# A change to a kernel

A Trainium2 kernel in Tile. Each change is traced through the code before it is run; then its result is given, and at the end why.

## The inputs

From the reference program:

~~~python
D_MODEL = 1024
BATCH = 1
SEQ = 256
DEPTH = 2
GRID_W = 64
CTX_LEN = 256
FOURIER_WIDTH = 256
FOURIER_GROUPS = 4
FOURIER_GROUP_DIM = FOURIER_WIDTH // FOURIER_GROUPS
ATTN_WIDTH = D_MODEL - FOURIER_WIDTH
DIFF_HEAD_DIM = 64
DIFF_HEADS = ATTN_WIDTH // (2 * DIFF_HEAD_DIM)
DIFF_SUBHEADS = 2 * DIFF_HEADS
DIFF_V_DIM = 2 * DIFF_HEAD_DIM
MIX_WIDTH = FOURIER_WIDTH + ATTN_WIDTH
IN_WIDTH = FOURIER_WIDTH + 3 * ATTN_WIDTH
Q_OFF = FOURIER_WIDTH
K_OFF = FOURIER_WIDTH + ATTN_WIDTH
V_OFF = FOURIER_WIDTH + 2 * ATTN_WIDTH
Q_BLOCK = 128
ROPE_BASE = 10000.0
ROPE_AXIS_DIM = DIFF_HEAD_DIM // 2
N_EXPERTS = 16
N_GROUPS = 4
EXPERTS_PER_GROUP = N_EXPERTS // N_GROUPS
TOP_K = 2
D_EXPERT = D_MODEL // 2
ALPHA = (2 * DEPTH) ** 0.25
BETA = (8 * DEPTH) ** -0.25
LN_EPS = 1e-5
kernel_name = "hybrid_fourier_diffattn_grouped_moe_dit"
_drawn_inputs = setup_inputs
def setup_inputs(seed: int = 0) -> dict:
    key = jax.random.key(seed)
    ks = jax.random.split(key, 20)
    def n(k, shape, s):
        return jax.random.normal(k, shape, jnp.float32) * s
    C = FOURIER_GROUP_DIM
    return {
        "x": n(ks[0], (BATCH, SEQ, D_MODEL), 1.0),
        "c": n(ks[1], (BATCH, D_MODEL), 1.0),
        "ctx": n(ks[2], (BATCH, CTX_LEN, D_MODEL), 1.0),
        "c_ctx": n(ks[3], (D_MODEL,), 1.0),
        "w_mod": n(ks[4], (DEPTH, D_MODEL, 6 * D_MODEL), D_MODEL ** -0.5),
        "b_mod": n(ks[5], (DEPTH, 6 * D_MODEL), 0.02),
        "w_in": n(ks[6], (DEPTH, D_MODEL, IN_WIDTH), D_MODEL ** -0.5),
        "w_fourier": n(ks[7], (DEPTH, FOURIER_GROUPS, C, C), C ** -0.5),
        "lam_qk": n(ks[8], (DEPTH, 4, DIFF_HEAD_DIM), 0.1),
        "subln_g": 1.0 + n(ks[9], (DEPTH, DIFF_V_DIM), 0.02),
        "w_out": n(ks[10], (DEPTH, MIX_WIDTH, D_MODEL), MIX_WIDTH ** -0.5 * BETA),
        "ln_attn_g": 1.0 + n(ks[11], (DEPTH, D_MODEL), 0.02),
        "ln_attn_b": n(ks[12], (DEPTH, D_MODEL), 0.02),
        "ln_ffn_g": 1.0 + n(ks[13], (DEPTH, D_MODEL), 0.02),
        "ln_ffn_b": n(ks[14], (DEPTH, D_MODEL), 0.02),
        "w_router": n(ks[15], (D_MODEL, N_EXPERTS), D_MODEL ** -0.5),
        "router_bias": n(ks[16], (N_EXPERTS,), 0.01),
        "w_gate": n(ks[17], (DEPTH, N_EXPERTS, D_MODEL, D_EXPERT), D_MODEL ** -0.5),
        "w_up": n(ks[18], (DEPTH, N_EXPERTS, D_MODEL, D_EXPERT), D_MODEL ** -0.5),
        "w_down": n(ks[19], (DEPTH, N_EXPERTS, D_EXPERT, D_MODEL), D_EXPERT ** -0.5 * BETA),
    }
def setup_inputs(seed=0):
    import zlib
    import numpy as np
    out = dict(_drawn_inputs(seed))
    spreads = {}
    factors = {'lam_qk': 3.328, 'subln_g': 5.919}
    for name, (base, spread) in spreads.items():
        noise = np.random.default_rng([zlib.crc32(name.encode()), seed]).standard_normal(out[name].shape)
        drawn = base * np.exp(spread * noise) if base else spread * noise
        out[name] = __import__('jax').numpy.asarray(drawn.astype(out[name].dtype))
    for name, factor in factors.items():
        out[name] = (out[name] * factor).astype(out[name].dtype)
    return out
~~~

## The kernel

This version passes the check below. Parts that the changes do not touch are left out, as marked.

~~~python
import math
from contextlib import ExitStack
import numpy as np
import concourse.bacc as bacc
import concourse.bass as bass
import concourse.tile as tile
from concourse import mybir
from concourse._compat import with_exitstack
from concourse.bass_utils import run_bass_kernel_spmd
F32 = mybir.dt.float32
F32R = mybir.dt.float32r
BF16 = mybir.dt.bfloat16
I32 = mybir.dt.int32
AF = mybir.ActivationFunctionType
ALU = mybir.AluOpType
AX = mybir.AxisListType.X
P = 128
D = 1024
SEQ = 256
CTX = 256
DEPTH = 2
HEADS = 6
HD = 64
AW = 768
FW = 256
INW = FW + 3 * AW
NE = 16
KS = [3, 5]
# ... lines 29 to 37 stand in the diff
FE = 512
ALPHA = (2 * DEPTH) ** 0.25
EPS = 1e-5
BIG = float(1 << 20)
NEG = -3.0e38
SWAP = [(i + 16) % 32 for i in range(32)]
@with_exitstack
def tile_dit(ctx: ExitStack, tc: tile.TileContext, a: dict, out: bass.AP):
    nc = tc.nc
    big = ctx.enter_context(tc.tile_pool(name="big", bufs=1))
    cst = ctx.enter_context(tc.tile_pool(name="cst", bufs=1))
    wp = ctx.enter_context(tc.tile_pool(name="wp", bufs=3))
    t2p = ctx.enter_context(tc.tile_pool(name="t2p", bufs=6))
    sm = ctx.enter_context(tc.tile_pool(name="sm", bufs=2))
    ps = ctx.enter_context(tc.tile_pool(name="ps", bufs=2, space=bass.MemoryType.PSUM))
    def slot(tag, name, shape=None, dt=F32):
        return big.tile(shape or [P, 4096], dt, name=name, tag=tag)
    def t2(name, shape=None, dt=F32):
        return t2p.tile(shape or [P, 512], dt, name=name, tag="t2")
    def pm(name):
        return ps.tile([P, 2, 512], F32, name=name, tag="m")
    def pt(name, shape=None):
        return ps.tile(shape or [P, 4, P], F32, name=name, tag="t")
    def py(name, shape=None):
        return ps.tile(shape or [P, 512], F32, name=name, tag="y")
    V, S, G, T = nc.vector, nc.scalar, nc.gpsimd, nc.tensor
    ident = cst.tile([P, P], F32, name="ident")
    nc.sync.dma_start(ident, a["c_ident"])
    cin = t2("cin", [8, 2, P])
    nc.sync.dma_start(cin[:, 0], a["c"].rearrange("o (j p) -> (o j) p", p=P))
    nc.sync.dma_start(cin[:, 1], a["c_ctx"].rearrange("(j p) -> j p", p=P))
    xres = slot("X", "xres", [P, 4, D])
    def load_x(t):
        src = a["ctx"] if t < 2 else a["x"]
        nc.sync.dma_start(xres[:, t], src[0, (t % 2) * P:(t % 2 + 1) * P, :])
# ... lines 73 to 76 left out
    cps = pt("cps")
    for s in range(2):
        T.transpose(cps[:, s, 0:8], cin[:, s], ident[0:8, 0:8])
    S.activation(cs[:, :, 1], cps[:, 0, 0:8], AF.Silu)
    S.activation(cs[:, :, 0], cps[:, 1, 0:8], AF.Silu)
    mrow = [tc.dram_tile([2, 6 * D], F32, name=f"mrow{l}") for l in range(DEPTH)]
# ... lines 83 to 101 left out
    def load_mod(l, q, i, tag, after=None):
        src = a["w_mod"][l, :, 2048 * q:2048 * (q + 1)].rearrange("(j p) n -> p j n", p=P)[:, 2 * i:2 * i + 2, :]
        if isinstance(tag, list):
            ws = [slot(k, f"wm{l}{q}{i}{k}", [P, 2048]) for k in tag]
            for jj, w in enumerate(ws):
# ... lines 107 to 118 left out
    def mod_tiles(l, q, tags):
        def bias():
            bt = t2(f"bt{l}{q}")
# ... lines 122 to 130 left out
        acc = (py if l else pt)(f"mod{l}{q}", [P, 512])
        for i in range(4):
            w = wmod.pop((l, q, i)) if (l, q, i) in wmod else load_mod(l, q, i, tags[i % len(tags)])
            for jj in range(2):
                j = 2 * i + jj
                for g in range(4):
                    mm_ = T.matmul(acc[32 * g:32 * g + 32, :], cs[:, j, :], w[jj][:, 512 * g:512 * g + 512],
                                   start=j == 0, stop=j == 7, tile_position=(0, 32 * g)).ins
                    if late and not first:
                        first.append(mm_)
                        behind(mm_, lnm[1], True)
# ... lines 142 to 145 left out
        ev = t2(f"ev{l}{q}")
        V.tensor_tensor(ev, acc, bt, op=ALU.add)
        if q == 2:
            V.tensor_scalar(ev[0:64], ev[0:64], 1.0, None, op0=ALU.add)
        if q == 0:
            tp = pt(f"modtp{l}")
            for c in range(4):
                T.transpose(tp[:, c], ev[:, c * P:(c + 1) * P], ident)
# ... lines 154 to 156 left out
        else:
            for s in range(2):
                nc.scalar.dma_start(
                    mrow[l][s, 2048 * q:2048 * (q + 1)].rearrange("(g n) -> g n", n=512), ev[s:128:32, :])
# ... lines 161 to 163 left out
    iq = ident.rearrange("p (v q r) -> p v q r", v=2, q=2)
# ... lines 165 to 171 left out
    def first_bias(hf):
        bt = t2(f"btf{hf}")
# ... lines 174 to 178 left out
    def first_half(hf, ws, bt):
        acc = pt(f"modf{hf}", [P, 512])
        for i in range(2):
            for jj in range(0, 4, 2):
                for v in range(2):
                    for odd in range(2):
                        r = 32 * (2 * v + odd)
                        j = 4 * i + jj + odd
                        T.matmul(acc[r:r + 32, :], cs[:, j, :], ws[i][:, jj + odd, v],
                                 start=j < 2, stop=j > 5, tile_position=(0, r))
            yield
        ev = t2(f"evf{hf}")
        V.tensor_tensor(ev, acc, bt, op=ALU.add)
        tp = pt(f"modtpf{hf}", [P, 4, 4])
# ... lines 193 to 197 left out
    def run_all(g):
        for _ in g:
            pass
    def bcast_rows(dst, src):
        for k in range(dst.shape[1]):
            nc.scalar.dma_start(dst[:, k], src[k:k + 1].to_broadcast([P, src.shape[1]]))
    def spread_rows(dst, src):
        nc.scalar.dma_start(dst[0:1], src.unsqueeze(0))
# ... lines 206 to 210 left out
    LO, HI = slice(0, SPL), slice(SPL, D)
    def cut(n):
        return slice(0, n), slice(n, D)
# ... lines 214 to 222 left out
    def ln_stats(src, nm, eng=V):
# ... lines 224 to 230 left out
        if eng is G:
# ... lines 232 to 237 left out
        return S.activation(dst, src, AF.Identity, bias=mv[:, 3:4], scale=mv[:, 2:3]).ins
    def split(raw, nm, place=None):
        if place is None:
            wh = wp.tile([P] + list(raw.shape[1:]), F32R, name="wh" + nm, tag="wh")
            wl = wp.tile([P] + list(raw.shape[1:]), F32R, name="wl" + nm, tag="wl")
        else:
            wh, wl = (place[:, v].rearrange("p (j n) -> p j n", j=raw.shape[1]) for v in range(2))
        S.activation(wh, raw, AF.Copy)
        V.tensor_tensor(wl, raw, wh.bitcast(F32), op=ALU.subtract)
        return wh, wl
    def mm3(o, xh, xl, wh, wl, start, stop):
        T.matmul(o, xh, wh, start=start, stop=False)
        T.matmul(o, xl, wh, start=False, stop=False)
        return T.matmul(o, xh, wl, start=False, stop=stop).ins
# ... lines 252 to 254 left out
    nall = [z[:, t] for z in (slot(k, "n" + k, [P, 2, D]) for k in ("QA", "QB")) for t in range(2)]
# ... lines 256 to 265 left out
    for t in range(4):
        mv = ln_stats(xres[:, t], f"a0{t}")
        ln_apply(nall[t], xres[:, t], mv)
        for hf in range(2):
            tp = pt(f"ntp0{t}{hf}")
            for c in range(4):
                j = 4 * hf + c
                T.transpose(tp[:, c], nall[t][:, j * P:(j + 1) * P], ident)
            if hf:
                V.tensor_copy(nT[:, 4 * hf:4 * hf + 4, t * P:(t + 1) * P], tp)
            else:
                S.activation(nT[:, 4 * hf:4 * hf + 4, t * P:(t + 1) * P], tp, AF.Copy)
# ... lines 278 to 289 left out
    nc.sync.dma_start(rbias, a["router_bias"].rearrange("(o e) -> o e", o=1).to_broadcast([P, NE]))
    rt0 = t2("rt0", [P, 2, P])
# ... lines 292 to 298 left out
    iota1 = cst.tile([P, P], BF16, name="iota1")
    G.tensor_copy(iota1, rt0[:, 1])
    info = cst.tile([P, KS[0] + 2, 4, 6], BF16, name="info")
    for c in range(2):
        G.tensor_copy(info[:, :, :, 3 * c], rtab[:, 32:33].unsqueeze(2).to_broadcast([P, KS[0] + 2, 4]))
        G.tensor_copy(info[:, :, :, 3 * c + 1], rtab[:, 40:44].unsqueeze(1).to_broadcast([P, KS[0] + 2, 4]))
# ... lines 305 to 309 left out
    held, copy, one, expert = rtab[:, 72:74], rtab[:, 74:75], rtab[:, 75:76], rtab[:, 76:77]
    steps64, copies = rtab[:, 80:88], rtab[:, 88:96]
    scal = []
    def head_scalars():
        for l in range(DEPTH):
            lam_init = 0.8 - 0.6 * math.exp(-0.3 * l)
            lqt = t2(f"lqt{l}", [P, 4, HD])
            nc.sync.dma_start(lqt, a["lam_qk"][l:l + 1].to_broadcast([P, 4, HD]))
            lpr = t2(f"lpr{l}", [P, 2, HD])
# ... lines 319 to 327 left out
    def attention_phase(l, combine=None, rtags=None):
# ... lines 329 to 333 left out
        def act_first(jq):
            js = slice(2 * jq, 2 * jq + 2)
# ... lines 336 to 343 left out
            S.activation(hh_[:, js], nT[:, js], AF.Copy)
# ... lines 345 to 347 left out
        def act_tile(t):
            s = t // 2
            comb = combine(t)
            while True:
                with ExitStack() as st:
                    for ins in lead if t < 2 else ():
                        st.enter_context(tc.issue_after(ins))
                    if next(comb, 0) == 0:
                        break
                yield
            mv = ln_stats(xres[:, t], f"a{l}{t}")
            n = xres[:, t] if t < 2 else wp.tile([P, D], F32, name=f"n{l}{t}", tag="wl")
            ln_apply(n, xres[:, t], mv)
# ... lines 361 to 363 left out
            for hf in range(2):
                tp = pt(f"ntp{l}{t}{hf}")
                for c in range(4):
                    j = 4 * hf + c
                    turned[0] = T.transpose(tp[:, c], n[:, j * P:(j + 1) * P], ident).ins
                full = t2(f"nf{l}{t}{hf}", [P, 4, P])
                for c in range(4):
                    j = 4 * hf + c
                    if hf or t != 2:
                        S.activation(full[:, c], tp[:, c], AF.Identity, scale=modT[l][:, 1, j, s:s + 1],
                                     bias=modT[l][:, 0, j, s:s + 1])
                    else:
                        V.tensor_scalar(full[:, c], tp[:, c], modT[l][:, 1, j, s:s + 1],
# ... lines 377 to 379 left out
                c1 = S.activation(dh, full, AF.Copy).ins
                c2 = V.tensor_tensor(dl, full, dh.bitcast(F32), op=ALU.subtract).ins
# ... lines 382 to 389 left out
        else:
# ... lines 391 to 399 left out
            for _ in zip(*first):
# ... lines 401 to 420 left out
        def rope(dst, lat, nm):
            w = t2("rp" + nm, [P, 2, SEQ])
# ... lines 423 to 444 left out
        def proj(ti):
# ... lines 446 to 451 left out
            while len(banks) < min(4, len(jobs)):
                m = pm(f"pj{l}{ti}{len(banks)}")
                banks += [m[:, 0], m[:, 1]]
            while len(banks) < len(jobs):
                banks.append(py(f"pjy{l}{ti}{len(banks)}"))
            for jq in range(4):
                wh, wl = split(w[:, 2 * jq:2 * jq + 2], f"i{l}{ti}{jq}")
                for bi, (kind, c, nn, ix) in enumerate(jobs):
                    o = banks[bi]
                    for jj in range(2):
                        j = 2 * jq + jj
                        st, sp = j == 0, j == 7
                        cc = slice(c - c0, c - c0 + nn)
                        if kind in "uv":
                            tk = slice(ix * P, ix * P + P)
                            mm3(o[:, 0:nn], hh_[:, j, tk], hl_[:, j, tk], wh[:, jj, cc], wl[:, jj, cc], st, sp)
                        else:
                            tk = slice(256, 512) if (last and kind == "q") else slice(0, 512)
                            turned[0] = mm3(o[:, tk], wh[:, jj, cc], wl[:, jj, cc], hh_[:, j, tk], hl_[:, j, tk],
# ... lines 471 to 481 left out
            for bi, (kind, c, nn, ix) in enumerate(jobs):
# ... lines 483 to 549 left out
        for _ in mods:
# ... lines 551 to 557 left out
                wraw[i] = wp.tile([P, 2, 512], F32, name=f"wor{l}{i}", tag="wl")
# ... lines 559 to 630 left out
        def weighted(t, h, e, mx, ob, ssq):
# ... lines 632 to 636 left out
            at = t2("at" + nm, [P, 4, P])
# ... lines 638 to 662 left out
        NT = len(lt)
# ... lines 664 to 685 left out
        def out_tile(t):
            fast = t == order[-1]
            dst = otb[fast]
            yp = [py(f"yo{l}{t}{b}") for b in range(2)]
# ... lines 690 to 733 left out
            n = wp.tile([P, D], F32, name=f"h2{l}{t}", tag="wl")
# ... lines 735 to 745 left out
                hp = wp.tile([P, D], F32, name=f"hp{l}{t}", tag="wl")
# ... lines 747 to 856 left out
        V.tensor_tensor(sel, sc, rbias.unsqueeze(1).to_broadcast([P, NT, NE]), op=ALU.add)
# ... lines 858 to 882 left out
        V.tensor_tensor(o1, s4, bc4(v1, n4), op=ALU.is_equal)
        V.tensor_tensor(v2, v2, v3, op=ALU.max)
        V.tensor_tensor(o1, o1, desc4.unsqueeze(1).to_broadcast([P, n4, 4]), op=ALU.mult)
        V.tensor_tensor(gs_, v1, v2, op=ALU.add)
        V.tensor_reduce(m1, o1, axis=AX, op=ALU.max)
        gv = gs_.rearrange("p (t g) -> p t g", g=4)
        V.tensor_reduce(mg, gv, axis=AX, op=ALU.max)
        V.tensor_tensor(o1, o1, bc4(m1, n4), op=ALU.is_equal)
        V.tensor_tensor(gsel, gv, bc4(mg, NT), op=ALU.is_equal)
        V.scalar_tensor_tensor(s2, o1, NEG, s4, op0=ALU.mult, op1=ALU.add)
        V.tensor_tensor(gsel, gsel, desc4.unsqueeze(1).to_broadcast([P, NT, 4]), op=ALU.mult)
        V.tensor_tensor(o2, s2, bc4(v2, n4), op=ALU.is_equal)
        V.tensor_reduce(mg, gsel, axis=AX, op=ALU.max)
        V.tensor_tensor(o2, o2, desc4.unsqueeze(1).to_broadcast([P, n4, 4]), op=ALU.mult)
        V.tensor_tensor(gsel, gsel, bc4(mg, NT), op=ALU.is_equal)
        V.tensor_reduce(m1, o2, axis=AX, op=ALU.max)
        gb = gsel.rearrange("p t g -> p (t g)").unsqueeze(2).to_broadcast([P, n4, 4])
        V.tensor_tensor(o1, o1, gb, op=ALU.mult)
        V.tensor_tensor(o2, o2, bc4(m1, n4), op=ALU.is_equal)
        V.tensor_tensor(o2, o2, gb, op=ALU.mult)
        ok1, ok2 = (o.rearrange("p (t g) i -> p t (g i)", g=4) for o in (o1, o2))
        ob = sm.tile([P, 4, NE], BF16, name=f"ob{l}", tag="r_ob", bufs=1)[:, 0:NT]
        V.tensor_tensor(ob, ok1, ok2, op=ALU.add)
# ... lines 906 to 934 left out
        nm = nbig + n["M"] + MORE[l]
# ... lines 936 to 941 left out
    def slots(l, NT, rt, pl):
# ... lines 943 to 965 left out
                    V.tensor_scalar(c, rest, float(P) if k == "X" else 0.0, None, op0=ALU.is_gt)
# ... lines 967 to 982 left out
                    V.tensor_scalar(b, b, float(pl["nm"]), None, op0=ALU.add)
# ... lines 984 to 1032 left out
        def rank(s, t):
            return rp[:, t, s:s + 1] if s < ks else rw[:, 0, t, ENTRY[s - ks]:ENTRY[s - ks] + 1]
# ... lines 1035 to 1045 left out
    def weight_ring(l, parts, other):
        ring = {"halves": parts, "i": 0, "n": 0}
        places = {}
# ... lines 1049 to 1075 left out
    HALF = [slice(512 * hf, 512 * hf + 512) for hf in range(2)]
# ... lines 1077 to 1082 left out
    def products(half_weight, weight, place):
        acs = {}
        def gate_up(parts, x, wg, wu, nm, by_row=None):
# ... lines 1086 to 1097 left out
        def silu(nm, i, n, gu):
            sg = t2(f"sg{nm}{i}")
# ... lines 1100 to 1102 left out
        def gate_up_split(x, wg, wu, nm, by_row):
            gu = pm("gu" + nm)
            for i, wt in enumerate((wg, wu)):
                w = weight(wt, f"w{i}{nm}")
                for jq in range(4):
                    wh, wl = split(w[jq // 2][:, 2 * (jq % 2):2 * (jq % 2) + 2], f"{i}{nm}{jq}", place())
                    for jj in range(2):
                        j = 2 * jq + jj
                        mm3(gu[:, i], *x(j), wh[:, jj], wl[:, jj], j == 0, j == 7)
# ... lines 1112 to 1116 left out
        def gate_up_pairs(parts, x, wg, wu, nm, by_row):
            gus = [pm(f"gu{nm}0")]
            w = [[None, None], [None, None]]
            for h in range(2):
                for i, wt in enumerate((wg, wu)):
# ... lines 1122 to 1125 left out
            def pair(k, j):
                n, gu = parts[k], gus[k]
                for i, r in enumerate((64, 0)):
                    for c in range(0, 64, n):
                        m = 8 * n
                        T.matmul(gu[r + c:r + c + n, 0, 0:m], x[k](j), row(i, j)[:, m * (c // n):m * (c // n + 1)],
                                 start=j == 0, stop=j == 7, tile_position=(0, r + c))
            late = 4
            for j in range(8):
                if parts[0] == P:
                    if j % 2 == 0:
                        ws = [split(w[i][j // 4][:, j % 4:j % 4 + 2], f"{i}{nm}{j}", place()) for i in range(2)]
                    for i, (wh, wl) in enumerate(ws):
                        mm3(gus[0][:, i], *x[0](j), wh[:, j % 2], wl[:, j % 2], j == 0, j == 7)
                else:
                    pair(0, j)
                if len(parts) > 1 and j >= late:
                    if j == late:
                        gus.append(pm(f"gu{nm}1"))
# ... lines 1145 to 1148 left out
            sgs = [silu(nm, k, n, gu) for k, (n, gu) in enumerate(zip(parts, gus))]
            yield
            for k, (n, gu) in enumerate(zip(parts, gus)):
                finish(nm, k, n, gu, sgs[k], by_row)
            yield
        def act_t(parts, nm):
            res = []
            for i, n in enumerate(parts):
                ac, keep = acs.pop((nm, i))
                r, m = SHAPE[n]
                tp = pt(f"acp{nm}{i}", [P, m // P, r])
                for c in range(m // P):
                    T.transpose(tp[:, c], ac[0:r, c * P:(c + 1) * P], ident[0:r, 0:r])
                if n == P:
                    h_, l_ = (t2(f"at{nm}{v}", [P, 4, n], F32R) for v in range(2))
                    S.activation(h_, tp, AF.Copy)
# ... lines 1165 to 1167 left out
                at = t2(f"at{nm}{i}", [P, m // P, r])
                S.activation(at, tp, AF.Copy)
                q = [at[:, j] for j in range(4)] if n == SMALL else [
                    at[:, j % 2, TINY * (j // 2):TINY * (j // 2) + TINY] for j in range(4)]
                res.append((n, q, keep))
            return res
        def down(ats, w, nm):
            res = []
            for k, (n, at, keep) in enumerate(ats):
                if n == P:
                    yp = [(py(f"yp{nm}{hf}"), HALF[hf]) for hf in range(2)]
                    for j in range(4):
                        wh, wl = split(w[j // 2][:, j % 2:j % 2 + 1], f"d{nm}{j}", place())
                        for y, cols in yp:
                            mm_ = mm3(y, at[0][:, j], at[1][:, j], wh[:, 0, cols], wl[:, 0, cols], j == 0, j == 3)
                else:
                    m = 8 * n
                    yp = [(keep[n * c:n * c + n, 0:m], slice(m * c, m * c + m)) for c in range(P // n)]
                    for j in range(4):
                        for c, (y, cols) in enumerate(yp):
                            mm_ = T.matmul(y, at[j], w[j // 2][:, j % 2, cols], start=j == 0, stop=j == 3,
                                           tile_position=(0, n * c)).ins
                res.append(yp)
            return res, mm_
        return gate_up, act_t, down
    def places_of(g, tl, rank, nm, dt=F32R):
        n = sum(z[2] for z in g)
        sw = t2("sw" + nm, [P, 2, P])
        c = 0
        for s, off, m in g:
            for i, t in enumerate(tl):
                hot(V, sw[:, i, c:c + m], rank(s, t), off)
            c += m
        bp = pt("bk" + nm, [P, 2, P])
        for i in range(2):
            T.transpose(bp[0:n, i], sw[:, i, 0:n], ident)
        bk = t2("bs" + nm, [P, 2, P], dt)
        S.activation(bk[0:n], bp[0:n], AF.Copy)
        return bk[0:n]
    def parts_of(d, z):
        S.activation(d[0], z, AF.Copy)
        V.tensor_tensor(d[1], z, d[0].bitcast(F32), op=ALU.subtract)
    def placed(o, bk, y):
        for v in range(2):
            T.matmul(o, bk, y[v], start=v == 0, stop=v == 1)
    def moe_far(l, lt, hd, yd, lgs, rtags):
        NT = len(lt)
# ... lines 1215 to 1218 left out
        SIZE, PARTS, ENTRY, NSL, NM = (pl[k] for k in ("size", "parts", "entry", "nsl", "nm"))
        NX = len(PARTS)
        XT = slot("HH", f"xT{l}", [P, 2, 2, 8, P], F32R)
        XY = slot("HL", f"xg{l}", [P, 4, D])
# ... lines 1223 to 1228 left out
        slot_table, slot_ranks, rank, share, shares = slots(l, NT, rt, pl)
        QX = []
        npl = [0]
        def place():
            npl[0] += 1
            if npl[0] == 4:
                QX.append(slot("QA", f"qx{l}", [P, 2, D], F32R))
# ... lines 1236 to 1238 left out
        gate_up, act_t, down = products(half_weight, weight, place)
# ... lines 1240 to 1245 left out
        def onehot(s, nm, eng):
            se = t2("se" + nm, [P, 4, P], BF16)[:, 0:NT, 0:SIZE[s]]
            for t in range(NT):
                hot(eng, se[:, t], rank(s, t))
            return se
        def dispatch(e0, en):
            ip = pt(f"ip{l}{e0}", [P, en, 6])
            n = SIZE[e0]
# ... lines 1254 to 1258 left out
        def slot_idx(s, tag="r_ix"):
            n = SIZE[s]
            inf = info[:, ks + s % 2, 0:NT]
            V.scalar_tensor_tensor(inf[:, :, 4], shares(s), float(TT), toff[:, 0:NT], op0=ALU.mult, op1=ALU.add)
            ip = pt(f"ips{l}{s}", [P, 6])[0:n]
# ... lines 1264 to 1267 left out
            finish_idx(ix[0:n], ip.unsqueeze(1), 1, f"s{l}{s}")
# ... lines 1269 to 1278 left out
        def transp(xg, n, nm):
            if n < P:
                x = t2("xs" + nm, [P, 8, n])
                tp = pt(f"xtp{nm}", [P, 8, n])
                for c in range(8):
                    T.transpose(tp[:, c], xg[0:n, c * P:(c + 1) * P], ident[0:n, 0:n])
                S.activation(x, tp, AF.Copy)
# ... lines 1286 to 1288 left out
            for hf in range(2):
                tp = pt(f"xtp{nm}{hf}")
                for c in range(4):
                    T.transpose(tp[:, c], xg[:, (4 * hf + c) * P:(4 * hf + c + 1) * P], ident)
                d = [x[:, v, 4 * hf:4 * hf + 4] for v in range(2)]
                S.activation(d[0], tp, AF.Copy)
# ... lines 1295 to 1297 left out
        def put(e, yp, ix, n, nm):
            ys = yout[e % len(yout)]
            for y, cols in yp:
                S.activation(ys[0:n, cols], y, AF.Copy)
            scattered[0] = G.indirect_dma_start(
                out=yd, out_offset=bass.IndirectOffsetOnAxis(ap=ix[0:n, 1:2], axis=0),
                in_=ys[0:n], in_offset=None, bounds_check=2 * TT - 1, oob_is_err=False).ins
        def add_back(s, yp, nm):
            wx = sm.tile([P, 2, 4], F32, name="wx" + nm, tag="r_wx")
            wd_ = wx[:, 1, 0:NT]
            G.tensor_tensor(wd_, cw[:, 1, 0:NT], cw[:, 0, 0:NT], op=ALU.subtract)
            G.tensor_tensor(wd_, wd_, shares(s), op=ALU.mult)
            G.tensor_tensor(wx[:, 0, 0:NT], wd_, cw[:, 0, 0:NT], op=ALU.add)
            n = SIZE[s]
            bk = places_of([(s, 0, n)], [NT - 2, NT - 1], rank, nm, F32)
            yf = wp.tile([P, D], F32, name="yf" + nm, tag="wl")[0:n]
            for c, (y, cols) in enumerate(yp):
                V.tensor_tensor(yf[:, cols], y, bc[n * c:n * c + n, 1, cols], op=ALU.mult)
            for t in range(2):
                o = pm(f"ab{nm}{t}")
                for hf in range(2):
                    T.matmul(o[:, hf], bk[:, t], yf[:, HALF[hf]], start=True, stop=True)
                xt_ = xres[:, 2 + t]
                added[0] = V.scalar_tensor_tensor(xt_, o.rearrange("p h n -> p (h n)"),
                                                  wx[:, 0, NT - 2 + t:NT - 1 + t], xt_,
                                                  op0=ALU.mult, op1=ALU.add).ins
        ixs = {e: idx[:, e] for e in range(ks)}
        gathered, xts = {}, {}
        def fetch(e):
            gathered[e] = gather(ixs[e], SIZE[e])
        def further(s):
            ixs[s] = slot_idx(s)
        def take(e):
            xts[e] = transp(gathered[e], SIZE[e], f"{l}_{e}")
# ... lines 1332 to 1343 left out
        def start(e):
            wg, wu, wds[e] = expert_weights(l, ne, e, ENTRY)
            gens[e] = gate_up(PARTS[e], xts[e], wview(wg, 8), wview(wu, 8), f"{l}_{e}")
        def steps(e, n):
            for _ in range(n):
                next(gens[e])
        def fore(e):
            return FORE0[SIZE[e] < P]
# ... lines 1352 to 1360 left out
        def add_y(YL, t):
            ti = lt.index(t)
            y0, y1 = (YL[:, 2 * (t % 2) + k] for k in range(2))
            xt_ = xres[:, t]
            S.activation(y0, y0, AF.Copy, scale=cw[:, 0, ti:ti + 1])
            lo, hi = cut(SPL if t >= 2 else SPL2)
            S.activation(y1[:, hi], y1[:, hi], AF.Copy, scale=cw[:, 1, ti:ti + 1])
            S.activation(xt_[:, hi], xt_[:, hi], AF.Copy, scale=ALPHA)
# ... lines 1369 to 1373 left out
        for e in range(NX):
            nm = f"{l}_{e}"
            if e == NX - 2:
# ... lines 1377 to 1379 left out
                ring.update(halves=left, i=0)
                bc = slot("VT", f"bcE{l}", [P, 4, D])
                bcast_rows(bc[:, 0:2], mrow[l][0:2, 5 * D:6 * D])
# ... lines 1383 to 1385 left out
            if e + 1 < NX:
                take(e + 1)
            if e + 1 + FD < NX:
                fetch(e + 1 + FD)
            steps(e, 9 - 1 - fore(e))
            if 0 < e < NX - 1 - ks:
                further(e + 1 + ks)
            wd = weight(dview(wds[e]), "wd" + nm)
            if e + 1 < NX:
                start(e + 1)
                steps(e + 1, 1)
            at = act_t(PARTS[e], nm)
            if e + 1 < NX:
                steps(e + 1, fore(e + 1) - 1)
            if e == NX - 1:
                YL = slot("KT", f"yl{l}", [P, 4, D])
# ... lines 1402 to 1407 left out
            (yp,), mm_ = down(at, wd, nm)
            done.append(mm_)
            if e == NX - 1:
                add_back(e, yp, nm)
            put(e, yp, ixs[e], SIZE[e], nm)
# ... lines 1413 to 1420 left out
        ring.update(halves=halves(free[3:]) + [("QA", 0), ("QB", 0)], i=0)
        n_s = nc.values_load(ne[0:1, NSL:NSL + 1], min_val=0, max_val=NM)
        stack = ExitStack()
        for i in range(MORE[l]):
            stack.enter_context(tc.If(n_s > pl["inline"] + i))
            s = NX + i
            nm = f"{l}_o{i}"
            wg, wu, wd = expert_weights(l, ne, s, ENTRY)
            ix = slot_idx(s, "r_ixo")
            run_all(gate_up([SMALL], transp(gather(ix, SMALL), SMALL, nm), wview(wg, 8), wview(wu, 8), nm))
            (yp,), _ = down(act_t([SMALL], nm), weight(dview(wd), "wd" + nm), nm)
            add_back(s, yp, nm)
            put(s, yp, ix, SMALL, nm)
# ... lines 1434 to 1437 left out
        def combine(t):
            xt_ = xres[:, t]
# ... lines 1440 to 1446 left out
    def moe_near(l, lt, hd, yd, lgs, rtags):
        NT = len(lt)
        ks = KS[l]
        pl = plan(l)
        SIZE, PARTS, ENTRY, NSL, NM = (pl[k] for k in ("size", "parts", "entry", "nsl", "nm"))
        NX = len(PARTS)
        groups = [list(range(ks))]
        for s in range(ks, NX):
            if SIZE[s] < P:
                if len(groups) == 1 or sum(SIZE[z] for z in groups[-1]) + SIZE[s] > 256:
                    groups.append([])
                groups[-1].append(s)
        HPs = slot("HL", f"hps{l}", [P, 2, 2, D], F32R)
        XS = slot("HH", f"xT{l}", [P, 2, 8, 256])
        acc = xres[:, 0:2]
        rt = routing(l, NT, lgs)
        sig, cw, rp, ok1, ok2, r4 = (rt[k] for k in ("sig", "cw", "rp", "ok1", "ok2", "r4"))
        for t in range(NT):
            S.activation(HPs[:, 0, t], acc[:, t], AF.Copy)
            V.tensor_tensor(HPs[:, 1, t], acc[:, t], HPs[:, 0, t].bitcast(F32), op=ALU.subtract)
        slot_table, slot_ranks, rank, share, _ = slots(l, NT, rt, pl)
# ... lines 1468 to 1473 left out
        def two():
            return [wp.tile([P, D], F32, name=f"w{k}x{l}", tag=k) for k in ("wh", "wl")]
        other = {5: lambda: [slot("QA", f"wq{l}", [P, 2048])], 12: lambda: [slot("QB", f"wu{l}", [P, 2048])]}
        other.update({i: two for i in (13, 14, 15)})
        ring, half_weight, weight = weight_ring(l, halves(rtags), other)
        gate_up, act_t, down = products(half_weight, weight, lambda: None)
# ... lines 1480 to 1484 left out
        def YB():
            if "y" not in late:
                late["y"] = slot("QA", f"yb{l}", [P, 2, 2, 512], F32R)
            return late["y"]
        def parts_(s):
            p = PARTS[s] if s < NX else [SMALL]
            return [(s, sum(p[:i]), n) for i, n in enumerate(p)]
        def group_hot(g, eng, nm):
            se = t2("sg" + nm, [P, 2, 256], F32R)
            c = sum(SIZE[s] for s in g)
            while c < 256:
                n = min(64, 256 - c)
                eng.tensor_scalar(se[:, :, c:c + n], iota1[:, 0:n].unsqueeze(1).to_broadcast([P, 2, n]), -1.0, None,
                                  op0=ALU.is_equal)
                c += n
            c = 0
            for s, off, n in (z for s in g for z in parts_(s)):
                for t in range(NT):
                    last_ = hot(eng, se[:, t, c:c + n], rank(s, t), off)
# ... lines 1504 to 1506 left out
        def by_rows(g, se, nm):
            todo = [z for s in g for z in parts_(s)]
            o = pt("wr" + nm, [P, 6])
            w = sm.tile([P, 6], F32, name="wr" + nm, tag="r_wr", bufs=4)
            c = 0
            for i, (s, off, n) in enumerate(todo):
                r = SHAPE[n][0]
                for q in range(0, r, n):
                    for t in range(NT):
                        kw = dict(tile_position=(0, q)) if n == TINY else {}
# ... lines 1517 to 1522 left out
            small = [i for i, z in enumerate(todo) if z[2] < P]
            if small:
                V.tensor_copy(w[0:64, small[0]:small[-1] + 1], o[0:64, small[0]:small[-1] + 1])
        def gather(g, k, se, ps_, nm):
            x = XS[:, k % 2]
            for c2 in ps_:
                o = pt(f"xtp{nm}{c2}", [P, 2, 256])
                for i in range(2):
                    c = 2 * c2 + i
                    for n, (v, t) in enumerate((v, t) for v in range(2) for t in range(NT)):
                        T.matmul(o[:, i], HPs[:, v, t, c * P:(c + 1) * P], se[:, t], start=n == 0, stop=n == 3)
                S.activation(x[:, 2 * c2:2 * c2 + 2], o, AF.Copy)
            c = 0
            for s in g:
                xts[s] = [(lambda o_, n_: lambda j: x[:, j, o_:o_ + n_])(c, SIZE[s])]
# ... lines 1538 to 1590 stand in the diff
        weights()
        by_rows(groups[0], se0, f"{l}g0")
        slot_ranks()
        gens, wds, ses = {}, {}, {}
        def start(e):
            wg, wu, wds[e] = expert_weights(l, ne, e, ENTRY)
            gens[e] = gate_up(PARTS[e], xts[e], wview(wg, 8), wview(wu, 8), f"{l}_{e}",
                              lambda i: row_weights[e, sum(PARTS[e][:i])])
        def steps(e, n):
            for _ in range(n):
                next(gens[e])
        def take(k, ps_=range(4)):
            if k not in ses:
                ses[k] = group_hot(groups[k], V, f"{l}g{k}")[0]
                by_rows(groups[k], ses[k], f"{l}g{k}")
# ... lines 1606 to 1610 left out
        takes = {}
        for k in range(1, len(groups)):
            e = max(1, groups[k - 2][-1] + 1 if k > 1 else 1, groups[k][0] - 2)
            for i in range(2):
                takes.setdefault(min(e + i, groups[k][0] - 1), []).append((take, k, [2 * i, 2 * i + 1]))
        for s in (s for s in range(NX) if SIZE[s] >= P):
            takes.setdefault(s - 1, []).append((take_big, s))
        start(0)
        with tc.issue_after(sig), tc.issue_after(first_se):
            steps(0, FORE1)
        for e in range(NX):
            nm = f"{l}_{e}"
            if e == NX - 4:
                gate, lng, lnb = (wp.tile([P, 1, D], F32, name=f"{n}E{l}", tag="wh") for n in "ghb")
# ... lines 1625 to 1631 stand in the diff
                    tt2(acc[:, t], acc[:, t], gate[:, 0], ALU.mult)
                    tt2(xt_, xt_, acc[:, t], ALU.add)
            steps(e, 1)
            for f, *args in takes.get(e, ()):
                f(*args)
            with tc.issue_after(done[-1]) if done else ExitStack():
                steps(e, 9 - 1 - FORE1)
            wd = weight(dview(wds[e]), "wd" + nm)
            if e + 1 < NX:
                with tc.issue_after(done[-1]) if done else ExitStack():
                    start(e + 1)
                    steps(e + 1, 1)
# ... lines 1644 to 1661 stand in the diff
            stack.enter_context(tc.If(n_s > pl["inline"] + i))
            s = NX + i
            nm = f"{l}_o{i}"
            wg, wu, wd = expert_weights(l, ne, s, ENTRY)
            se = group_hot([s], G, nm)[0]
            by_rows([s], se, nm)
# ... lines 1668 to 1675 stand in the diff
            mv = ln_stats(xt_, f"e{l}{t}", G)
            ln_affine(xt_, mv, lng[:, 0], lnb[:, 0], *cut(SPL1))
            yield
            nc.sync.dma_start(out[0, (t - 2) * P:(t - 1) * P, :], xt_)
            yield
        return combine
    combine, free = moe_far(0, *attention_phase(0))
    combine = moe_near(1, *attention_phase(1, combine, free))
    gens = [combine(t) for t in (2, 3)]
    for _ in zip(*gens):
        pass
    for g in gens:
        run_all(g)
def _consts():
# ... lines 1690 to 1692 left out
    row = (tok // 64).astype(np.float32)
# ... lines 1694 to 1722 left out
    for l in range(DEPTH):
        for e in range(KS[l]):
            rt[ex == e, 72 + l] = -ROWS[ORDER[l][e]][0]
# ... lines 1726 to 1728 left out
    rt[:, 80:88] = np.arange(8) * SMALL
# ... lines 1730 to 1740 left out
def kernel(**inputs):
    ins = {n: np.asarray(inputs[n]) for n in _INS}
    ins.update(_consts())
# ... lines 1744 to 1746 left out
    out = nc.dram_tensor("out", (1, SEQ, D), F32, kind="ExternalOutput").ap()
# ... lines 1748 to 1751 left out
~~~

## The check

Each version is built for the chip and then run in the instruction-level simulator with its race detector on. The run must end, and the outputs must be finite and agree with the reference within bounds. A version can fail by a data race, a semaphore race, a deadlock, NaN or inf, wrong values, a read of memory that it has not written, or a refusal by the build. The simulator fills memory that was never written with NaN and refuses most reads of bytes that still belong to an earlier tile. Tile gives a tile its slot at its first write; tiles of one tag take their slots in the order in which the code first writes them, while other ready work may be reordered; a deadlock over slots is found when the kernel is built.

## Change 1, to the kernel above

~~~diff
--- before.py
+++ after.py
@@ -29,9 +29,9 @@
 SMALL = 64
 TINY = 32
 PACE = 3
-ROWS = {"X": [P, SMALL], "L": [P], "M": [SMALL], "S": [TINY]}
-ORDER = ["LLM" "LMLMLSLMLSLMS", "SSSSS" "XSMSLMSMSS"]
-MORE = [12, 8]
+ROWS = {"X": [P, TINY], "L": [P], "M": [SMALL], "S": [TINY]}
+ORDER = ["LLM" "LMLMLSLMLSLMS", "SSSSS" "XSSLMSSMMS"]
+MORE = [12, 9]
 FORE0 = [4, 2]
 FORE1 = 3
 NG = 4
@@ -1538,53 +1538,89 @@
                 c += SIZE[s]
         def gather_big(s, se, nm):
             x = XB()
-            if SIZE[s] > P:
-                xr = t2("xr" + nm, [P, 8, SMALL])
+            m = SIZE[s] - P
+            if m:
+                xr = t2("xr" + nm, [P, 8, m])
             for c in range(8):
                 o = pt(f"xtb{nm}{c}", [P, 2, 256])
                 for v in range(2):
                     for t in range(NT):
                         T.matmul(o[:, v], HPs[:, v, t, c * P:(c + 1) * P], se[:, t], start=t == 0, stop=t == NT - 1)
                 S.activation(x[:, c], o[:, :, 0:P], AF.Copy)
-                if SIZE[s] > P:
-                    V.tensor_copy(xr[:, c], o[:, 0, P:P + SMALL])
-                    V.tensor_tensor(xr[:, c], xr[:, c], o[:, 1, P:P + SMALL], op=ALU.add)
+                if m:
+                    V.tensor_copy(xr[:, c], o[:, 0, P:P + m])
+                    V.tensor_tensor(xr[:, c], xr[:, c], o[:, 1, P:P + m], op=ALU.add)
             xts[s] = [lambda j: (x[:, j, 0], x[:, j, 1])]
-            if SIZE[s] > P:
+            if m:
                 xts[s].append(lambda j: xr[:, j])
         pending, done, gated = [], [], {}
         def places(g, nm, direct=False):
             return places_of(g, range(NT), rank, nm, F32 if direct else F32R)
-        def keep(part, yp, direct=False):
+        def keep(part, yp):
+            n = part[2]
+            if n == P:
+                ys = [[t2(f"yl{l}_{part[0]}{v}{hf}", dt=F32R) for hf in range(2)] for v in range(2)]
+                for hf, (y, _) in enumerate(yp):
+                    parts_of([ys[v][hf] for v in range(2)], y)
+                return ys
             k = sum(z[2] for z in pending)
-            n = part[2]
             pending.append(part)
-            if direct:
-                gated.update({hf: t2(f"yg{l}_{part[0]}{hf}")[0:n] for hf in range(2)})
-            for c, (y, cols) in enumerate(yp):
+            for y, cols in yp:
                 hf, d = cols.start // 512, slice(cols.start % 512, (cols.stop - 1) % 512 + 1)
-                if direct:
-                    V.tensor_tensor(gated[hf][:, d], y, gate[n * c:n * c + n, 0, cols], op=ALU.mult)
-                else:
-                    parts_of([YB()[k:k + n, v, hf, d] for v in range(2)], y)
+                parts_of([YB()[k:k + n, v, hf, d] for v in range(2)], y)
         begun = set()
-        def add_back(bk, nm, direct=False):
+        def add_back(bk, nm, ys=None):
             n = bk.shape[0]
-            pending.clear()
+            if ys is None:
+                ys = [[YB()[0:n, v, hf] for hf in range(2)] for v in range(2)]
+                pending.clear()
             for t in range(NT):
                 for hf in range(2):
                     o = py(f"ab{nm}{t}{hf}")
-                    if direct:
-                        T.matmul(o, bk[:, t], gated[hf], start=True, stop=True)
-                    else:
-                        placed(o, bk[:, t], [YB()[0:n, v, hf] for v in range(2)])
-                    d = xres[:, 2 + t, HALF[hf]] if direct else acc[:, t, HALF[hf]]
-                    if direct or t in begun:
+                    placed(o, bk[:, t], [ys[v][hf] for v in range(2)])
+                    d = acc[:, t, HALF[hf]]
+                    if t in begun:
                         V.tensor_tensor(d, d, o, op=ALU.add)
                     else:
                         V.tensor_copy(d, o)
-                if not direct:
-                    begun.add(t)
+                begun.add(t)
+        def add_direct(part, yp, nm):
+            s, _, n = part
+            bk = places([part], nm, True)
+            gated = [t2(f"yg{nm}{hf}")[0:n] for hf in range(2)]
+            for c, (y, cols) in enumerate(yp):
+                hf, d = cols.start // 512, slice(cols.start % 512, (cols.stop - 1) % 512 + 1)
+                V.tensor_tensor(gated[hf][:, d], y, gate[n * c:n * c + n, 0, cols], op=ALU.mult)
+            for t in range(NT):
+                for hf in range(2):
+                    o = py(f"ab{nm}{t}{hf}")
+                    T.matmul(o, bk[:, t], gated[hf], start=True, stop=True)
+                    d = xres[:, 2 + t, HALF[hf]]
+                    V.tensor_tensor(d, d, o, op=ALU.add)
+        def last_places(part, nm):
+            sw = t2("sw" + nm, [P, 2, P])
+            for t in range(NT):
+                V.tensor_scalar(sw[:, t].rearrange("p (q n) -> p q n", q=4),
+                                iota1[:, 0:TINY].unsqueeze(1).to_broadcast([P, 4, TINY]), rank(part[0], t), None,
+                                op0=ALU.is_equal)
+            bp = pt("bk" + nm, [P, 2, P])
+            for t in range(NT):
+                T.transpose(bp[:, t], sw[:, t], ident)
+            bk = t2("bs" + nm, [P, 2, P])
+            S.activation(bk, bp, AF.Copy)
+            return bk
+        def add_last(bk, y, nm):
+            yg = t2("yg" + nm, [P, 256])
+            V.tensor_tensor(yg, y, gateq, op=ALU.mult)
+            for t in range(NT):
+                o = pm(f"ab{nm}{t}")
+                for q in range(4):
+                    r = slice(TINY * q, TINY * q + TINY)
+                    T.matmul(o[:, q // 2, 256 * (q % 2):256 * (q % 2) + 256], bk[r, t], yg[r], start=True, stop=True,
+                             tile_position=(TINY * q, 0))
+                for hf in range(2):
+                    d = xres[:, 2 + t, HALF[hf]]
+                    V.tensor_tensor(d, d, o[:, hf], op=ALU.add)
         se0, first_se = group_hot(groups[0], V, f"{l}g0")
         ne = slot_table()
         gather(groups[0], 0, se0, range(4), f"{l}g0")
@@ -1625,7 +1661,11 @@
                 spread_rows(gate, mrow[l][1:2, 5 * D:6 * D])
                 spread_rows(lng, a["ln_ffn_g"][l:l + 1])
                 spread_rows(lnb, a["ln_ffn_b"][l:l + 1])
-            if e == NX - 2:
+                gateq = wp.tile([P, 256], F32, name=f"gq{l}", tag="wl")
+                for q in range(4):
+                    nc.scalar.dma_start(gateq[TINY * q:TINY * q + TINY],
+                                        mrow[l][1:2, 5 * D + 256 * q:5 * D + 256 * q + 256].to_broadcast([TINY, 256]))
+            if e == NX - 1:
                 for t in range(NT):
                     xt_ = xres[:, 2 + t]
                     S.activation(xt_, xt_, AF.Copy, scale=ALPHA)
@@ -1644,18 +1684,27 @@
             at = act_t(PARTS[e], nm)
             if e + 1 < NX:
                 steps(e + 1, FORE1 - 1)
-            direct = e >= NX - 2
             mine = parts_(e)
-            groups_ = [pending + mine[:1]] + [[z] for z in mine[1:]]
-            room = sum(z[2] for z in groups_[-1])
-            flush = [True] * (len(mine) - 1) + [direct or e == NX - 3 or room + PARTS[e + 1][0] > P or room % PARTS[e + 1][0]]
-            bks = [places(g, f"{nm}{i}", direct) if f else None for i, (g, f) in enumerate(zip(groups_, flush))]
+            if e == NX - 1:
+                bk = last_places(mine[0], nm)
+                _, mm_ = down(at, wd, nm)
+                add_last(bk, at[0][2][:, 0:256], nm)
+                break
+            small = [z for z in mine if z[2] < P]
+            full = pending + small
+            room = sum(z[2] for z in full)
+            nxt_ = [z[2] for e_ in range(e + 1, NX) for z in parts_(e_) if z[2] < P]
+            flush = small and (e == NX - 2 or (nxt_ and (room + nxt_[0] > P or room % nxt_[0])))
+            large = places(mine[:1], f"{nm}l") if mine[0][2] == P else None
+            bk = places(full, nm) if flush else None
             yps, mm_ = down(at, wd, nm)
             done.append(mm_)
-            for i, (z, yp, bk) in enumerate(zip(mine, yps, bks)):
-                keep(z, yp, direct)
-                if bk is not None:
-                    add_back(bk, f"{nm}{i}", direct)
+            for z, yp in zip(mine, yps):
+                ys = keep(z, yp)
+                if ys is not None:
+                    add_back(large, f"{nm}l", ys)
+            if flush:
+                add_back(bk, nm)
         n_s = nc.values_load(ne[0:1, NSL:NSL + 1], min_val=0, max_val=NM)
         stack = ExitStack()
         for i in range(MORE[l]):
@@ -1668,8 +1717,7 @@
             gather([s], i, se, range(4), nm)
             run_all(gate_up([SMALL], xts[s], wview(wg, 8), wview(wu, 8), nm, lambda i_: row_weights[s, 0]))
             (yp,), _ = down(act_t([SMALL], nm), weight(dview(wd), "wd" + nm), nm)
-            keep(parts_(s)[0], yp, True)
-            add_back(places(parts_(s), nm, True), nm, True)
+            add_direct(parts_(s)[0], yp, nm)
         stack.close()
         def combine(t):
             xt_ = xres[:, t]
~~~

### Trace

1. The hunks in order.
- H1: `ROWS["X"]` becomes `[P, TINY]` (160 rows); layer 1's `ORDER` tail becomes "XSSLMSSMMS"; `MORE[1]` goes from 8 to 9.
- H2: `gather_big` sizes `xr` and the PSUM slices by `m = SIZE[s] - P`.
- H3: `keep` puts a 128-row part into four `t2` tiles; `add_back` takes `ys`; new `add_direct`, `last_places`, `add_last` (tags t2, t, y, m).
- H4: new `gateq` in tag "wl", four DMAs from `mrow` at `e == NX - 4`; the gating of `acc` moves to `e == NX - 1`.
- H5: new flush rule; the last slot goes through `last_places`, `down`, `add_last`, then `break`.
- H6: the overflow loop calls `add_direct`.

2. H1. Layer 1's string is "SSSSS" plus ten letters, so NX = 15 as before. Slots: 0-4 S, 5 X, 6 S, 7 S, 8 L, 9 M, 10 S, 11 S, 12 M, 13 M, 14 S. Slot 14 is TINY, which `last_places` and `add_last` assume. Groups after the first five: slots 6, 7, 9, 10, 11, 12 sum to 32+32+64+32+32+64 = 256; 13 and 14 form the next with 96. `plan` and `slots` are mostly left out, so the capacity arithmetic cannot be followed.

3. H2. For X, m = 32: `xr` is [P, 8, 32] and reads `o[:, v, 128:160]`, inside the 256 columns each matmul writes. The add has one PSUM input. For L, m = 0 and `xr` is skipped. Closed.

4. H5, flush by hand. `room` is pending plus this slot's small rows.
- e=0..2: room 32, 64, 96, next 32; 96+32 = 128 is not above P, remainder 0, no flush.
- e=3: room 128, flush.
- e=4: room 32. e=5 (X): its TINY part lands at k=32, room 64; the large part is added back at once.
- e=6: room 96, next 32, no flush. e=7: room 128, flush.
- e=8 (L): `small` is empty, `flush` is falsy.
- e=9: M at k=0, room 64. e=10: k=64, room 96. e=11: k=96, room 128, flush.
- e=12: k=0, room 64, next 64, no flush. e=13: k=64, room 128, `e == NX - 2`, flush.

Every k+n is at most 128, and each flush covers 128 rows that `keep` wrote. `acc` is complete after e=13, and the gating at the top of e=14 follows it in trace order. The first `add_back` at e=3 copies for both t and fills `begun`. No row is lost.

5. Does tag t2 (6 slots) deadlock at e=5? Before `down` the live tiles are `h_`, `l_`, the small `at`, `large`'s `bs` and briefly `sw`, at most five. `h_`, `l_` and `at` are last read by the matmuls in `down`, which precede the writes of `ys`. Then four `ys` plus `bs` make five. Tiles held by slot 6's half-run generator sit partly in omitted lines, so the count cannot be finished. A sixth long-lived tile fits, a seventh would not.

6. H4, `gateq`. Partitions 32q..32q+31 receive gate columns 256q..256q+255, all 128 partitions and 256 columns, from the row that `gate` already reads. In `down`, n = 32 gives m = 256 and `keep[32c:32c+32, 0:256]` holds columns 256c onward, which matches. Tag "wl" has 3 slots and `gateq` holds one from e=11 to the end. `two()` also takes "wh" tiles, while gate, lng and lnb hold all three "wh" slots from e=11. The ring lines that call `other[13..15]` are left out, so whether those requests fall before e=11 is not shown; with `gateq` two "wl" slots remain either way.

7. `last_places`. `sw[:, t]` viewed as [P, 4, 32] gets the one-hot of `rank(14, t)` against `iota1[:, 0:32]` four times, so all 128 columns are written. The transposes write `bp[:, 0]` and `bp[:, 1]` whole, and `bk[32q + i, t, token]` repeats the selector in each quadrant. The body of `hot` is left out; this part's offset is 0. Operands are legal: VectorE SBUF to SBUF, ScalarE PSUM to SBUF.

8. `add_last`, first line. `at[0][2]` is the PSUM `keep` of the TINY part; `down` writes columns 0:256 in all four quadrants with `start=j == 0`. `V.tensor_tensor(yg, y, gateq)` has one PSUM input, all from partition 0. `yg` is fully written before the matmuls read it.

9. `add_last`, the matmuls. `o = pm(...)` is [P, 2, 512] fp32: `o[:, 0]` is one 2 KiB bank, `o[:, 1]` the next. With K = 32 and M = 128 (`bk[r, t]` is [32, 128]):
- q=0: row tile (0, 0), bank 0, columns 0:256, partitions 0-127.
- q=1: row tile (32, 0), bank 0, columns 256:512, partitions 0-127.
- q=2: row tile (64, 0), bank 1, columns 0:256.
- q=3: row tile (96, 0), bank 1, columns 256:512.

The written-bits do no harm: each matmul has `start=True, stop=True`, and q=1's start clears bits, not q=0's data. The tile positions match the start partitions of `bk[r]` and `yg[r]`.

10. Can q=0 and q=1 write bank 0 together? The Trainium skill, TensorE: Matmul & The Clock Gate, states that matmuls start and end in program order, but that those in distinct row groups run concurrently, a few nanoseconds apart. The Trainium skill, PSUM — Partial Sum Buffer, states that different column tiles may share a bank, different row tiles may not at the same time, software must synchronise them, and disjoint columns of one bank and quadrant still collide. Here q=0 and q=1 are different row tiles writing the same bank in all four quadrants, back to back. They share no data dependency, since their columns differ, and Tile gives two TensorE instructions queue order only. No printed line puts a wait or another engine's access between them. The same holds for q=2 and q=3 in bank 1, and for both t. The tiled matmuls elsewhere in the printed code use `tile_position=(0, x)`, column tiles, so this is the first row tiling. The conflict is present on every schedule, as `e == NX - 1` is outside any `tc.If`.

11. H6. `add_direct` with n = 64: m = 512, c = 0, 1; `gated[c]` is fully written from `y` and `gate[64c:64c+64]`, then read by full matmuls into separate `py` tiles. It repeats the removed direct path, with `places` moved earlier; `sw`, `bs` and two `yg` fit in t2. The removed direct branches carried no waits beyond tile dependencies. The `break` skips `done.append`, which the printed loop no longer needs.

12. Weighing. The flush schedule, layouts and new reads close in steps 3, 4, 6, 7, 8 and 11. A slot deadlock in t2 or "wl" would come first, at the build, but is only possible and rests on omitted lines. The unsynchronised row-tile writes of steps 9 and 10 are certain from the printed lines. The forecast is a PSUM bank conflict in `add_last`, between the matmuls q=0 and q=1, reported as a data race.

Verdict before the run: it fails with a data race (chance of passing: 10 in 100).

### Result

The version failed with a data race.

~~~text
PsumBankConflict: PSUM bank conflict (core 0): PE WRITE(ab1_140_9973) and the earlier PE WRITE(ab1_140_9973) both use PSUM bank 2, partitions 0-31, and nothing orders them: the earlier instruction is PE instruction #4467 and engine PE is only synchronized with PE instructions through #4466. PSUM collision: two Tensor Engine matmuls from different row tiles (stationary operands at SBUF partitions 0 and 32, tiling mode 32x128) write the same PSUM bank quadrant (partitions 0-127 and 0-127) without ordering. The PE array runs different row tiles of one tiling mode concurrently; on trn2 this is NRT error 1004 (PSUM_COLLISION) at 4 or more fp32 columns per matmul and silently wrong sums at 1-2 columns.
Prior Instruction I-9974 :  PE Matmult wait:S[Activation_49]>=786 out=[dt.float32@ab1_140_9973_set:[[1024, 128], [1, 256]]] in=[dt.float32@yg1_14_9971_set:[[256, 32], [1, 256]], dt.float32@bs1_14_9953_set:[[256, 32], [1, 128]]] start_tensor_calc=True stop_tensor_calc=True tile_size=(32, 128) tile_position=(0, 0) 
Current Instruction I-9975 :  PE Matmult out=[dt.float32@ab1_140_9973_set+256:[[1024, 128], [1, 256]]] in=[dt.float32@yg1_14_9971_set+8192:[[256, 32], [1, 256]], dt.float32@bs1_14_9953_set+8192:[[256, 32], [1, 128]]] start_tensor_calc=True stop_tensor_calc=True tile_size=(32, 128) tile_position=(32, 0) 
~~~

## Trying a fix

Steps 9 and 10 found it: I-9974 is `add_last`'s q=0 at tile position (0, 0), I-9975 its q=1 at (32, 0), both writing `ab1_140` in PSUM bank 2. Four separate banks, from two `pm` tiles per token tile, supply the missing separation and keep the row tiling.

~~~diff
--- before.py
+++ after.py
@@ -1614,12 +1614,12 @@
             V.tensor_tensor(yg, y, gateq, op=ALU.mult)
             for t in range(NT):
-                o = pm(f"ab{nm}{t}")
+                o = [pm(f"ab{nm}{t}{hf}") for hf in range(2)]
                 for q in range(4):
                     r = slice(TINY * q, TINY * q + TINY)
-                    T.matmul(o[:, q // 2, 256 * (q % 2):256 * (q % 2) + 256], bk[r, t], yg[r], start=True, stop=True,
+                    T.matmul(o[q // 2][:, q % 2, 0:256], bk[r, t], yg[r], start=True, stop=True,
                              tile_position=(TINY * q, 0))
                 for hf in range(2):
-                    d = xres[:, 2 + t, HALF[hf]]
-                    V.tensor_tensor(d, d, o[:, hf], op=ALU.add)
+                    d = xres[:, 2 + t, HALF[hf]].rearrange("p (q n) -> p q n", q=2)
+                    V.tensor_tensor(d, d, o[hf][:, :, 0:256], op=ALU.add)
         se0, first_se = group_hot(groups[0], V, f"{l}g0")
         ne = slot_table()
~~~

Each q of one t now writes its own bank, and t=1 reuses a slot only after t=0's add has read it. Tag "m" has two slots, both now needed at once; a slot likely held by `keep` is freed once `yg` has read it, before these matmuls. PSUM space is unchanged, and the 512 added columns match by view. A fault in values or in the overflow loop, hidden by the early stop, is the main risk. Chance of passing: 83 in 100.

The patched version passed the check.

The run confirms that `add_last` passes once each q of one t owns a bank; the patched version was not run on a chip. The patch cures the fault and keeps the row tiling. It gives up an overlap: both slots of tag "m" serve one t, so t=1's matmuls wait for t=0's adds. That `keep` likely held such a slot was a guess at left-out lines. The printed code shows no other place to mend.

## Why change 1 failed

The rule comes from the Trainium skill, PSUM — Partial Sum Buffer: different row tiles may not write one bank at the same time, and software must keep them apart. Before the change the last slot's matmuls in `add_back` had no row positions and each wrote its own `py` tile. A chip would be harmed: the same page reports error 1004 at 4 or more columns per matmul, and these write 256 (not run).

The trace in hindsight. Steps 9 and 10 decided it. Step 10's q=2/q=3 and t=1 conflicts follow from the code but are not reported; the repair removes them too. Steps 2, 5 and 6 rested on left-out lines (`plan`, `slots`, the generator's t2 tiles, the ring lines that call `other[13..15]`), and step 10's "first row tiling" covers printed code only. The run got past the build, so the slot deadlocks feared in t2 and "wl" did not occur; the patched version's pass, with those lines unchanged, settles capacity and layout for the test's inputs in the simulator.

To carry over. When a change adds matmuls with different row positions `r` in `tile_position=(r, c)`, map each output to its PSUM bank: two row tiles writing one bank and quadrant with no wait between them can collide even at disjoint columns, so give each row tile its own bank or make the later write wait until the earlier one has completed.
